# A change to a kernel

A Trainium2 kernel in raw Bass. Each change is traced through the code before it is run; then its result is given, and at the end why.

## The inputs

From the reference program:

~~~python
D_MODEL = 1024
BATCH = 1
SEQ = 512
DEPTH = 1
CHUNK = 64
QBLK = 128
ATT_HEADS = 16
ATT_HEAD_DIM = 64
ATT_WIDTH = ATT_HEADS * ATT_HEAD_DIM
POOL_WINDOWS = (2, 4, 8, 16)
POOL_GROUPS = len(POOL_WINDOWS)
POOL_WIDTH = D_MODEL
POOL_GROUP_DIM = POOL_WIDTH // POOL_GROUPS
SSM_EXPAND = 2
SSM_INNER = SSM_EXPAND * D_MODEL
SSM_HEAD_DIM = 64
SSM_HEADS = SSM_INNER // SSM_HEAD_DIM
SSM_GROUPS = 4
SSM_HEADS_PER_GROUP = SSM_HEADS // SSM_GROUPS
SSM_STATE = 128
SSM_CONV = 4
SSM_CONV_DIM = SSM_INNER + 2 * SSM_GROUPS * SSM_STATE
N_BRANCHES = 3
N_EXPERTS = 16
N_EXPERT_GROUPS = 4
EXPERTS_PER_GROUP = N_EXPERTS // N_EXPERT_GROUPS
TOP_K = 2
EXPERT_DFF = 512
MOE_BLOCK = 256
DEEPNORM_ALPHA = (2 * DEPTH) ** 0.25
DEEPNORM_BETA = (8 * DEPTH) ** -0.25
LN_EPS = 1e-5
RMS_EPS = 1e-6
IN_SPLITS = (ATT_WIDTH, ATT_WIDTH, ATT_WIDTH, ATT_HEADS, POOL_WIDTH,
             SSM_INNER, SSM_CONV_DIM, SSM_HEADS, N_BRANCHES * D_MODEL)
IN_WIDTH = sum(IN_SPLITS)
DEPTH_2 = 2
def setup_inputs(seed=0):
    out = dict(first_inputs(seed))
    for name, value in second_inputs(seed + 1).items():
        if name != "x":
            out[name + "_2"] = value
    return out
def setup_inputs(seed=0):
    import zlib
    import numpy as np
    out = dict(_drawn_inputs(seed))
    spreads = {}
    factors = {'b_forget': 44.68,
     'pool_scale': 3.384,
     'conv_b': 8.0,
     'd_skip': 6.687,
     'ssm_norm_w': 3.836,
     'b_ada': 2.943,
     'ln_ffn_b': 2.697,
     'mla_q_norm_2': 8.0,
     'mla_kv_norm_2': 8.0,
     'ssm_log_dt_2': 61.976,
     'ssm_a_re_2': 64.0,
     'ssm_a_im_2': 55.736,
     'ssm_b_re_2': 64.0,
     'ssm_b_im_2': 64.0,
     'ssm_c_re_2': 64.0,
     'ssm_c_im_2': 64.0,
     'ssm_b_glu_2': 64.0,
     'mlp_b1_2': 8.0,
     'mlp_b2_2': 6.092,
     'mod_mix_b_2': 8.0,
     'mod_ffn_b_2': 5.072,
     'ln_mix_b_2': 3.735,
     'ln_ffn_b_2': 3.889}
    for name, (base, spread) in spreads.items():
        noise = np.random.default_rng([zlib.crc32(name.encode()), seed]).standard_normal(out[name].shape)
        drawn = base * np.exp(spread * noise) if base else spread * noise
        out[name] = __import__('jax').numpy.asarray(drawn.astype(out[name].dtype))
    for name, factor in factors.items():
        out[name] = (out[name] * factor).astype(out[name].dtype)
    return out
~~~

## The kernel

This version passes the check below. Parts that the changes do not touch are left out, as marked.

~~~python
from contextlib import ExitStack, contextmanager
import math
import concourse.bass as bass
from concourse import mybir
# ... lines 5 to 10 stand in the diff
P = 128
D = 1024
KD = D // P
T = 512
TB = T // P
STRIP = 512
FT = STRIP // P
HALF = STRIP // 2
HT = HALF // P
HEADS, HD = 16, 64
G_SSM, R_SSM, P_SSM, N_SSM = 4, 8, 64, 128
SSM_INNER = G_SSM * R_SSM * P_SSM
KG = SSM_INNER // G_SSM // P
KI = SSM_INNER // P
CONV = 4
XBC_TILES = (SSM_INNER + 2 * G_SSM * N_SSM) // P
Q0, K0, V0 = 0, D, 2 * D
F0 = 3 * D
U0 = F0 + HEADS
Z0 = U0 + D
XBC0 = Z0 + SSM_INNER
B0 = XBC0 + SSM_INNER
C0 = B0 + G_SSM * N_SSM
DT0 = XBC0 + XBC_TILES * P
GATE0 = DT0 + G_SSM * R_SSM
IN_WIDTH = GATE0 + 3 * D
POOL_WINDOWS = (2, 4, 8, 16)
PAD = max(POOL_WINDOWS)
NE, EG, DFF = 16, 4, 512
KE = DFF // P
TOP = 2
SPILL = (TOP * T - NE) // P
NBLK = NE + SPILL + 1
ALPHA_1 = 2 ** 0.25
LN_EPS, RMS_EPS = 1e-5, 1e-6
MLA_HEADS, NOPE, ROPE, VD = 8, 128, 64, 128
QL, KVL = 256, 128
GC, STATE = 16, 64
S5_GROUPS = D // GC
S5_TILES = S5_GROUPS * STATE // P
DF2 = 4 * D
K2 = DF2 // P
ALPHA_2 = 4 ** 0.25
NEG = -1e30
ALIGN = 512
TWO_PI = 2 * math.pi
PI_SAFE = 3.1415925
PI_A = 6.28125
PI_B = 0.0019350051879882812
PI_C = TWO_PI - PI_A - PI_B
ROUND = 12582912.0
S5_CHUNK = 8
S5_CHUNKS = T // S5_CHUNK
S5_HALF = S5_CHUNK // 2
VECTORS = [
    ("c", 8), ("b_ada", 48), ("pool_scale", 8), ("conv_b", 24), ("ssm_norm_w", 16), ("ln_mix_g", 8), ("ln_mix_b", 8),
    ("conv_w", 96), ("ln_ffn_g", 8), ("ln_ffn_b", 8), ("c_2", 8), ("mla_kv_norm_2", 1), ("mla_q_norm_2", 2),
    ("mod_mix_b_2", 48), ("mod_ffn_b_2", 48), ("ssm_a_re_2", 32),
    ("mlp_b1_2", 64), ("mlp_b2_2", 16), ("ssm_a_im_2", 32), ("ssm_d_2", 8), ("ssm_b_glu_2", 8),
    ("ln_mix_g_2", 16), ("ln_mix_b_2", 16), ("ln_ffn_g_2", 16), ("ln_ffn_b_2", 16),
]
def vector_places():
    at, places = 0, {}
    for name, rows in VECTORS:
        if at % P + rows > P:
            at += P - at % P
        places[name] = (at, rows)
# ... lines 78 to 107 left out
    def sb(self, name, shape, dt=F32, stack=None):
        row = 4 * math.prod(shape[1:])
        return (stack or self.stack).enter_context(self.nc.sbuf_tensor(name, shape, dt, align_bytes=ALIGN if row >= ALIGN else 32))
# ... lines 111 to 150 left out
def opening_stage(k, plain, xt, xn, qkv):
# ... lines 152 to 157 left out
    with k.stage("opening", "rows_zeroed", "first_rows", "rows_loaded", *(f"x_loaded{b}" for b in range(TB)), "pool_step", "consts_ready",
                 "first_turned", "params_turned", "params_copied", "block_turned", "x_copied", "summed", "mean_ready", "squared", "log_done",
                 "root_done", "scaled", "n_turned", "n_copied", "exp_done", "silu_step", "silu_done", *(f"strip{n}" for n in range(2 * STRIPS)),
# ... lines 161 to 191 left out
        def _(sp):
# ... lines 193 to 201 left out
            load_rows(sp, later_rows, s["rows_loaded"])
# ... lines 203 to 220 left out
        def _(pe):
# ... lines 222 to 226 left out
            def turn_tile(c):
# ... lines 228 to 231 left out
                for b in range(TB):
                    pe.wait_ge(s["scaled"], b + 1)
# ... lines 234 to 268 left out
            for kk in range(KD):
                if kk == KD - 2:
                    pe.wait_ge(s["rows_loaded"], 16 * len(later_rows))
# ... lines 272 to 283 left out
        def _(act):
# ... lines 285 to 302 left out
            for b in range(TB):
                act.wait_ge(s["mean_ready"], b + 1)
# ... lines 305 to 308 left out
            act.activation(rstd[:], var[:], ACT.Ln, scale=1.0 / D, bias=k.eps_ln[:]).then_inc(s["log_done"], 1)
            act.wait_ge(s["log_done"], 1)
            act.activation(rstd[:], rstd[:], ACT.Exp, scale=-0.5).then_inc(s["root_done"], 1)
# ... lines 312 to 339 left out
        def _(dve):
# ... lines 341 to 367 left out
            for b in range(TB):
                dve.wait_ge(s[f"x_loaded{b}"], 16)
                step(dve.tensor_reduce(total[:, b:b + 1], xt[:, b, :], AX.X, ALU.add))
                dve.tensor_scalar(mean[:, b:b + 1], total[:, b:b + 1], -1.0 / D, None, ALU.mult).then_inc(s["mean_ready"], 1)
# ... lines 372 to 375 left out
            dve.wait_ge(s["mean_ready"], TB)
            dve.wait_ge(s["root_done"], 1)
            for b in range(TB):
                dve.wait_ge(s["block_turned"], b + 1)
                dve.tensor_scalar(xt[:, b, :], xt[:, b, :], mean[:, b:b + 1], rstd[:, b:b + 1], ALU.add, ALU.mult).then_inc(s["scaled"], 1)
# ... lines 381 to 455 left out
class SplitProducts:
    SEMS = ("raw_loaded0", "raw_loaded1", "raw_loaded2", "raw_loaded3", "high_done", "low_done", "half_used", "x_high", "x_low")
    PRIMED = ("low_done", "half_used")
    def __init__(self, k, s, sb, parts=None):
# ... lines 460 to 464 left out
    def load(self, sp, n, src, base=0):
# ... lines 466 to 496 left out
    def __init__(self, k, block, s, sb, w, x=None, then=None, x_parts=None, ahead=None, parts=None):
# ... lines 498 to 570 left out
            turn(n)
            if n >= 1:
                weigh(n - 1)
        weigh(n_units - 1)
    def vector(dve, i):
        base = n_units * i
        step = Steps(dve, s["soft_step"], 2 * base)
        def row_max(n):
            b = units[n][1]
            dve.wait_ge(s["scores_done"], 1 + base + n + 1)
            diagonal = ps[:, n % 3, b * P:(b + 1) * P]
            step(dve.tensor_tensor(diagonal, diagonal, k.future_mask[:], ALU.add))
            if n == 0:
                dve.wait_ge(s["exp_done"], 1 + base)
            dve.tensor_reduce(nmax[:, n:n + 1], ps[:, n % 3, 0:(b + 1) * P], AX.X, ALU.max, negate=True).then_inc(s["max_done"], 1)
        def normalise(n):
            b = units[n][1]
            dve.wait_ge(s["exp_done"], 1 + base + n + 1)
            step(dve.reciprocal(rinv[:, n:n + 1], rsum[:, n:n + 1]))
            row = p_tiles[:, n % 3, 0:(b + 1) * P]
            dve.tensor_scalar(row, row, rinv[:, n:n + 1], None, ALU.mult).then_inc(s["probs_done"], 1)
        row_max(0)
        for n in range(n_units):
            if n + 1 < n_units:
                row_max(n + 1)
            normalise(n)
        return step.n
    def scalar(act, i):
        base = n_units * i
        def exponent(n):
            b = units[n][1]
            act.wait_ge(s["max_done"], base + n + 1)
            if n >= 3:
                act.wait_ge(s["turned"], base + n - 2)
            act.activation(p_tiles[:, n % 3, 0:(b + 1) * P], ps[:, n % 3, 0:(b + 1) * P], ACT.Exp, bias=nmax[:, n:n + 1],
                           accum_out=rsum[:, n:n + 1]).then_inc(s["exp_done"], 1)
        def copy_turned(n):
            b = units[n][1]
            act.wait_ge(s["turned"], base + n + 1)
            if n >= 2:
                act.wait_ge(s["weighed"], 1 + base + n - 1)
            act.activation(pt_tiles[:, n % 2, 0:(b + 1) * P], ps[:, 3 + n % 2, 0:(b + 1) * P], ACT.Copy).then_inc(s["turned_copied"], 1)
        exponent(0)
        for n in range(n_units):
            if n + 1 < n_units:
                exponent(n + 1)
            copy_turned(n)
    return tensor, vector, scalar
SOFTMAX = ("scores_done", "exp_done", "probs_done", "turned", "turned_copied", "weighed", "max_done", "soft_step", "o_copied")
def attention_stage(k, o, scratch, parts, halves, spare):
    ps, w_in = k.ps, k.ins["w_in"][0]
    pairs, duals = HEADS // 2, TB
    UNITS = 2 * duals
    MOD_SLOTS, MOD_HALVES = 3, 6
    MOD_STRIPS, MOD_KD = MOD_HALVES // 2, KD // 2
    MOD_TILES = MOD_STRIPS * FT
    GROUP = 32
    mod_matrices = (k.ins["mod_mix_w_2"], k.ins["mod_ffn_w_2"])
    with k.stage("attention", "bias_loaded", "forget_step", "forget_act", "w_high", "w_low", "proj_done", "proj_copied", "v_turned", "v_copied",
                 "f_summed", "f_stored", "dt_copied", "dt_stored", "f_loaded0", "f_loaded1", "mask_ready", "scores_done", "max_done", "exp_done", "inv_done", "probs_done", "turned", "turned_copied",
                 "weighed", "o_copied", "mod_loaded0", "mod_loaded1", "mod_loaded2", "mod_step", "mod_used", "mod_summed",
                 "mod_rows_copied", "mod_turned", "mod_copied", "late_loaded0", "late_loaded1", "late_loaded2", "late_used", "silu_wide", primed=("w_high", "w_low") * 3 + ("proj_done",)) as (block, s, sb):
        raw, mod_w = k.qkv_raw, k.mod_w
        bias = sb("bias", [HEADS, 1])
        f_v, f_e, f_ln, ones, f_sum = (scratch[0:HEADS, j, :] for j in (0, 1, 2, 3, 7))
        qt, kt = sb("qt", [P, 2, T]), sb("kt", [P, 2, T])
        v = sb("v", [P, 2, TB, P])
# ... lines 638 to 644 stand in the diff
        silu_wide = sb("silu_wide", [P, KD, GROUP])
        late = [m.rearrange("p (k n) -> p k n", k=MOD_KD) for m in (spare, k.w[:, 0, KD // 2 * STRIP:], k.w[:, 1, 0:KD // 2 * STRIP])]
        final = pairs - 1
        @block.sync
        def _(sp):
            k.clear(sp)
            def load_mod(m):
                i, j = m // MOD_HALVES, m % MOD_HALVES
                st, half = (j, 0) if i == final else (j // 2, j % 2)
                if m >= MOD_SLOTS:
                    sp.wait_ge(s["mod_used"], m - MOD_SLOTS + 1)
                sp.dma_start(mod_w[m % MOD_SLOTS], half_strip(i, st, half)).then_inc(s[f"mod_loaded{m % MOD_SLOTS}"], 16)
            def half_strip(i, st, half):
                layer, strip_no = i // (pairs // 2), i % (pairs // 2) * MOD_STRIPS + st
                rows = slice(half * MOD_KD * P, (half + 1) * MOD_KD * P)
                w = mod_matrices[strip_no // (3 * D // STRIP)][layer][rows, :]
                return columns(w, strip_no % (3 * D // STRIP) * STRIP)
            def load_forget(i):
                src = k.forget_store[2 * i:2 * i + 2, :].rearrange("(o h) t -> o h t", o=1).to_broadcast([P, 2, T])
                sp.dma_start(f_rows[:, i % 2], src).then_inc(s[f"f_loaded{i % 2}"], 16)
            sp.dma_start(bias[:], k.ins["b_forget"].rearrange("l h -> h l")).then_inc(s["bias_loaded"], 16)
            for j in range(MOD_SLOTS):
                load_mod(j)
            for dst, name in ((k.dt_bias, "dt_bias"), (k.a_log, "a_log")):
                sp.dma_start(dst[:], k.ins[name].rearrange("l h -> h l"), allow_slow_non_contiguous=True).then_inc(k.small_loaded, 16)
            sp.wait_ge(s["dt_copied"], 1)
            sp.dma_start(k.dt_raw, dt).then_inc(s["dt_stored"], 16)
            sp.wait_ge(s["f_summed"], 1)
            sp.dma_start(k.forget_store, f_sum).then_inc(s["f_stored"], 16)
            sp.wait_ge(s["f_stored"], 16)
            load_forget(0)
            load_forget(1)
            for i in range(pairs):
                for j in range(MOD_HALVES):
                    if i >= 1 and i + 1 < pairs and j == MOD_SLOTS:
                        sp.wait_ge(s["max_done"], UNITS * i)
                        load_forget(i + 1)
                    if j == (MOD_SLOTS if i == 0 else 0) and i + 2 < pairs:
                        sp.wait_ge(s["w_low"], 3 * (i + 1))
                        load_qkv(k, sp, i + 2)
                    if i == final - 1 and j == 0:
                        sp.wait_ge(s["w_low"], 3 * pairs)
                        halves.load(sp, 0)
                    if i == final - 1 and j >= MOD_SLOTS:
                        st = j - MOD_SLOTS
                        sp.dma_start(late[st], half_strip(final, st, 1)).then_inc(s[f"late_loaded{st}"], 16)
                    if MOD_SLOTS <= MOD_HALVES * i + j < MOD_HALVES * final + MOD_SLOTS:
                        load_mod(MOD_HALVES * i + j)
            sp.wait_ge(s["late_used"], 1)
            halves.load(sp, 1)
            halves.load(sp, 2)
            sp.wait_ge(s["mod_summed"], pairs)
            halves.load(sp, 3)
            sp.wait_ge(s["dt_stored"], 16)
        @block.tensor
        def _(pe):
            def project(i, j, first, last):
                bank = (4, 5, 7)[j] if i == 0 else 7
                if first == 0:
                    pe.wait_ge(s["w_low"], 3 * i + j + 1)
                    if i > 0 and j == 0:
                        pe.wait_ge(s["v_copied"], i)
                    elif i > 0:
                        pe.wait_ge(s["proj_copied"], 3 * i + j)
                for kk in range(first, last):
                    for n, (w, x) in enumerate(((0, 0), (0, 1), (1, 0))):
                        mm = pe.matmul(ps[:, bank, :], parts[:, j, w, kk, :], k.hp[:, x, kk, :], start=(kk == 0 and n == 0),
                                       stop=(kk == KD - 1 and n == 2))
# ... lines 713 to 719 left out
            def scores(i, b):
# ... lines 721 to 728 left out
                for hh in range(2):
                    unit = UNITS * i + 2 * b + hh
                    pe.matmul(ps[:, unit % 4, b * P:n], eye[:], mask[:], start=False, stop=True).then_inc(s["scores_done"], 1)
# ... lines 732 to 815 left out
        def _(act):
# ... lines 817 to 859 left out
            act.activation(eye[:], k.ident[:], ACT.Copy).then_inc(s["mask_ready"], 1)
            act.activation(mask[:], k.future_mask[:], ACT.Copy, scale=-1.0).then_inc(s["mask_ready"], 1)
# ... lines 862 to 1843 left out
def residual_stage(k, name, halves, x, x_parts, alpha, gate, mod_rows, first, router):
    ps = k.ps
    base, N = halves.first[name], D // HALF
    norm_sems = [f"norm_{x}" for x in TokenNorm.SEMS]
    with k.stage(name, "x_high", "x_low", "x_scaled", "seventh_done", "evicted", "rows_stored", "router_loaded", "wide_ready", *norm_sems) as (block, s, sb):
# ... lines 1849 to 1876 left out
        def _(act):
            k.sums.copy(act, (0, 2))
            def scaled(first, last):
# ... lines 1880 to 1885 left out
            scaled(0, 4)
            halves.high(act, base + 2)
            scaled(4, KD)
# ... lines 1889 to 1892 left out
            act.wait_ge(norm.s["var_ready"], 1)
            act.activation(norm.rstd, norm.rstd, ACT.Ln, bias=k.eps_ln[:]).then_inc(norm.s["log_done"], 1)
            act.wait_ge(norm.s["log_done"], 1)
            act.activation(rstd, norm.rstd, ACT.Exp, scale=-0.5).then_inc(norm.s["root_done"], 1)
# ... lines 1897 to 1936 left out
class Router:
# ... lines 1938 to 1946 left out
    def widen(self, pool, shift, loaded, done):
# ... lines 1948 to 1951 left out
        for first, col in ((0, shift + KD), (SHIFT, shift)):
# ... lines 1953 to 1984 left out
    def load(self, sp, n, h, e=None):
# ... lines 1986 to 2024 left out
def routing_stage(k, m, mod_rows, router):
# ... lines 2026 to 2030 left out
    with k.stage("routing", "consts_ready", "centred", "x_copied", "x_kept", "n_ready", "rows_ready", "rows_loaded", "wide_loaded", "scaled", "x_ready", "y_turned",
                 "y_scaled", "squared", "logits_done", "bias_ready", "var_ready", "log_done", "root_done", "turn_ready", "pair_ready", "pair_turned",
# ... lines 2033 to 2064 left out
        def _(sp):
# ... lines 2066 to 2068 left out
            sp.dma_start(row_pair, mod_rows[0:2, :]).then_inc(s["rows_loaded"], 16)
# ... lines 2070 to 2104 left out
        def _(pe):
# ... lines 2106 to 2137 left out
            pe.wait_ge(s["rows_loaded"], 16)
# ... lines 2139 to 2166 left out
        def _(act):
# ... lines 2168 to 2173 left out
            def affine(c):
                act.wait_ge(s["scaled"], c + 1)
# ... lines 2176 to 2192 left out
            act.wait_ge(s["var_ready"], 1)
            act.activation(var[:], var[:], ACT.Ln, bias=k.eps_ln[:]).then_inc(s["log_done"], 1)
            act.wait_ge(s["log_done"], 1)
            act.activation(root[:], var[:], ACT.Exp, scale=-0.5).then_inc(s["root_done"], 1)
            act.wait_ge(s["root_done"], 1)
# ... lines 2198 to 2224 left out
        def _(dve):
# ... lines 2226 to 2231 left out
            def scaled(c):
                dve.tensor_tensor(k.x[:, c, :], k.x[:, c, :], rstd, ALU.mult).then_inc(s["scaled"], 1)
# ... lines 2234 to 2238 left out
            def centred(c):
                dve.scalar_tensor_tensor(out=k.x[:, c, :], in0=ps[:, 1, :], scalar=-1.0 / D, in1=k.x[:, c, :], op0=ALU.mult,
                                         op1=ALU.add).then_inc(s["centred"], 1)
            scaled(0)
            centred(4)
            centred(5)
            scaled(1)
            centred(6)
            centred(7)
            for c in range(2, KD):
                if c >= 4:
                    dve.wait_ge(s["centred"], c - 3)
                scaled(c)
# ... lines 2252 to 2263 left out
            dve.scalar_tensor_tensor(out=var[:], in0=var[:], scalar=1.0 / D, in1=square[:], op0=ALU.mult, op1=ALU.subtract).then_inc(s["var_ready"], 1)
# ... lines 2265 to 2268 left out
            dve.wait_ge(s["root_done"], 1)
# ... lines 2270 to 2576 left out
def combine_stage(k, m, mod_rows, latent):
    ps = k.ps
    with k.stage("combine", "first_scaled", "added", "vec_step", "mean_ready", "squared", "log_done", "root_done", "normed", "turned",
# ... lines 2580 to 2596 left out
        def _(dve):
            step = Steps(dve, s["vec_step"])
            def normed(b):
                dve.wait_ge(s["root_done"], b + 1)
# ... lines 2601 to 2624 left out
        def _(act):
# ... lines 2626 to 2632 left out
            for b in range(TB):
# ... lines 2634 to 2636 left out
                act.activation(sq, rows[0][:, b, :], ACT.Copy, scale=-1.0 / D, accum_out=mean[:, b:b + 1]).then_inc(s["mean_ready"], 1)
                act.wait_ge(s["mean_ready"], b + 1)
                act.activation(sq, rows[0][:, b, :], ACT.Square, bias=mean[:, b:b + 1], accum_out=var[:, b:b + 1]).then_inc(s["squared"], 1)
                act.wait_ge(s["squared"], b + 1)
                act.activation(root[:, b:b + 1], var[:, b:b + 1], ACT.Ln, scale=1.0 / D, bias=k.eps_ln[:]).then_inc(s["log_done"], 1)
                act.wait_ge(s["log_done"], b + 1)
                act.activation(root[:, b:b + 1], root[:, b:b + 1], ACT.Exp, scale=-0.5).then_inc(s["root_done"], 1)
# ... lines 2644 to 2664 left out
def latent_stage(k, loads, cq, ckv, k_pe, cos, sin):
    ps = k.ps
    half = ROPE // 2
    with k.stage("latent", "freq_ready", "pos_loaded", "h_ready", "pos_ready", "angle_done", "vec_step", "sin_done", "proj_done", "sq_done", "ms_done", "log_done",
                 "root_done") as (block, s, sb):
# ... lines 2670 to 2711 left out
        def _(act):
# ... lines 2713 to 2721 left out
            def invert(j):
                act.wait_ge(s["ms_done"], j + 1)
                act.activation(root[:, j, :], ps[:, 5 + j, :], ACT.Ln, scale=1.0 / NORMS[j][0], bias=k.eps_rms[:]).then_inc(s["log_done"], 1)
                act.wait_ge(s["log_done"], j + 1)
                act.activation(root[:, j, :], root[:, j, :], ACT.Exp, scale=-0.5).then_inc(s["root_done"], 1)
# ... lines 2727 to 2731 left out
        def _(dve):
# ... lines 2733 to 2746 left out
            for j, (_, first, n, norm) in enumerate(NORMS):
                dve.wait_ge(s["root_done"], j + 1)
# ... lines 2749 to 2993 left out
class TokenNorm:
    SEMS = ("sum_ready", "shift_done", "shifted", "d_added", "squared", "q_added", "mean_done", "var_done", "spread", "var_ready", "log_done",
            "root_done", "centred", "normed")
    FIRST = 2 * P
    def __init__(self, k, s, name, bank, sq, d_sum, q_sum):
        self.k, self.x, self.sq, self.d_sum, self.q_sum = k, k.x, sq, d_sum, q_sum
        self.shift, self.mean, self.var = (k.ps[:, bank + j, :] for j in range(3))
        self.s = {x: s[f"{name}_{x}"] for x in self.SEMS}
        self.rstd = d_sum
    def pe_shift(self, pe):
        s = self.s
        pe.wait_ge(s["sum_ready"], 1)
        pe.matmul(self.shift, self.k.ones[:], self.d_sum, start=True, stop=True).then_inc(s["shift_done"], 1)
    def pe_sums(self, pe):
# ... lines 3008 to 3012 left out
        for c in (KD - 2, KD - 1):
            pe.wait_ge(s["shifted"], c + 1)
            mm = pe.matmul(self.mean, ones, self.x[:, c, :], start=False, stop=(c == KD - 1))
            if c == KD - 1:
                mm.then_inc(s["mean_done"], 1)
# ... lines 3018 to 3020 left out
    def act_square(self, act, c):
        s = self.s
        act.wait_ge(s["shifted"], c + 1)
# ... lines 3024 to 3026 left out
    def act_spread(self, act):
        s = self.s
        act.wait_ge(s["mean_done"], 1)
        act.activation(self.q_sum, self.mean, ACT.Square, scale=1.0 / D).then_inc(s["spread"], 1)
    def act_root(self, act):
        s = self.s
        act.wait_ge(s["var_ready"], 1)
        act.activation(self.rstd, self.rstd, ACT.Ln, bias=self.k.eps_ln[:]).then_inc(s["log_done"], 1)
        act.wait_ge(s["log_done"], 1)
        act.activation(self.rstd, self.rstd, ACT.Exp, scale=-0.5).then_inc(s["root_done"], 1)
    def dve_sum(self, dve):
        dve.tensor_tensor(self.d_sum, self.x[:, 0, :], self.x[:, 1, :], ALU.add).then_inc(self.s["sum_ready"], 1)
    def dve_shift(self, dve, c):
# ... lines 3040 to 3042 left out
        dve.scalar_tensor_tensor(out=x, in0=self.shift, scalar=-1.0 / self.FIRST, in1=x, op0=ALU.mult, op1=ALU.add).then_inc(s["shifted"], 1)
    def dve_add(self, dve, c):
        s = self.s
        dve.wait_ge(s["shifted"], c + 1)
        if c >= 2:
            dve.wait_ge(s["d_added"], c - 1)
        before = self.x[:, 0, :] if c == 1 else self.d_sum
# ... lines 3050 to 3055 left out
        before = self.sq[:, 0, :] if c == 1 else self.q_sum
# ... lines 3057 to 3070 left out
    def dve_centre(self, dve, c):
# ... lines 3072 to 3074 left out
        dve.scalar_tensor_tensor(out=x, in0=self.mean, scalar=-1.0 / D, in1=x, op0=ALU.mult, op1=ALU.add).then_inc(s["centred"], 1)
    def dve_var(self, dve):
        s = self.s
        dve.wait_ge(s["var_done"], 1)
        dve.scalar_tensor_tensor(out=self.rstd, in0=self.var, scalar=1.0 / D, in1=self.q_sum, op0=ALU.mult,
                                 op1=ALU.subtract).then_inc(s["var_ready"], 1)
    def dve_scale(self, dve, c):
        s, x = self.s, self.x[:, c, :]
        if c == 0:
            dve.wait_ge(s["root_done"], 1)
        dve.wait_ge(s["centred"], c + 1)
        dve.tensor_tensor(x, x, self.rstd, ALU.mult).then_inc(s["normed"], 1)
class WeightSums:
# ... lines 3088 to 3099 left out
    def form(self, pool, products):
        two, three, right, four = (self.total(n) for n in range(4))
        pool.wait_ge(self.copied, 64)
        for n, (dst, src, behind) in enumerate(((two, self.block(0, 1), 12), (right, self.block(1, 1), 22), (three, right, 54), (four, three, 62))):
            pool.wait_ge(products, behind)
            pool.dma_start(dst, src, accum_op=ALU.add).then_inc(self.formed, 16)
# ... lines 3106 to 3115 left out
def tail_stage(k, layer, w_mix, x_parts, big, divided, ahead, beside, later):
# ... lines 3117 to 3126 left out
    norm_sems = [f"{a}_{x}" for a in ("mix", "ffn") for x in TokenNorm.SEMS]
    with k.stage(name, "high_done", "low_done", "tile_done", "cols_step", "x_scaled", "evicted", "h_done", "x_high", "x_low", "x_ready",
                 "relu_done", "squared", "hidden_high", "hidden_low", "added", "next_high", "next_low",
                 *norm_sems, *S5Parameters.SEMS) as (block, s, sb):
# ... lines 3131 to 3183 left out
        def _(pool):
# ... lines 3185 to 3188 left out
            scale, shift, gate = (k.mod[:, ffn + j * KD:ffn + (j + 1) * KD] for j in (1, 0, 2))
            step(pool.tensor_tensor(vec[:, H_SCALE], g1, scale, ALU.mult))
            step(pool.tensor_tensor(vec[:, H_SHIFT], sh1, scale, ALU.mult))
            step(pool.tensor_tensor(vec[:, H_SHIFT], vec[:, H_SHIFT], shift, ALU.add))
# ... lines 3193 to 3196 left out
            scale, shift = (k.mod[:, mix + 24 + j * KD:mix + 24 + (j + 1) * KD] for j in (1, 0))
            step(pool.tensor_tensor(vec[:, N_SCALE], g2, scale, ALU.mult))
            step(pool.tensor_tensor(vec[:, N_SHIFT], sh2, scale, ALU.mult))
            step(pool.tensor_tensor(vec[:, N_SHIFT], vec[:, N_SHIFT], shift, ALU.add))
# ... lines 3201 to 3385 left out
                norm.dve_centre(dve, 1)
                norm.dve_var(dve)
                norm.dve_centre(dve, 2)
                norm.dve_centre(dve, 3)
                for c in range(KD):
                    norm.dve_scale(dve, c)
                    if c + 4 < KD:
                        norm.dve_centre(dve, c + 4)
                    if c >= 1:
                        x_low(c - 1, parts_before)
                x_low(KD - 1, parts_before)
            low(0)
            low(1)
            for n in range(RES):
                if n + 2 <= RES:
                    low(n + 2)
                if n == RES - 1:
                    low(EXTRA)
                for c in range(2 * n, 2 * n + 2):
                    evict(c)
                    if c >= KD - 2:
                        mix_norm.dve_shift(dve, c)
                if n < RES - 1:
                    mix_norm.dve_pair(dve, n)
            normalise(mix_norm, 0)
            low(EXTRA + 1)
            for n in range(RES, N):
                i, m = of(n)
                if m < UP:
                    square(n)
                if EXTRA + 1 < n + 2 < N:
                    low(n + 2)
                if m < UP:
                    hidden_low(n)
                elif (m - UP) % 2 == 1:
                    if n == N - 1:
                        for j in range(2):
                            dve.wait_ge(s["next_high"], j + 1)
                            ahead.low(dve, j, s["next_low"])
                    add(n)
                    g = (m - UP) // 2
                    if i == STEPS - 1 and g < GROUPS - 1:
                        ffn_norm.dve_pair(dve, g)
                beside.beside(n)
            normalise(ffn_norm, KD)
            for j in range(2, 4):
                dve.wait_ge(s["next_high"], j + 1)
                ahead.low(dve, j, s["next_low"])
def closing_stage(k, layer, w_mix, x_parts, big, divided, sums, out):
    ps, w1 = k.ps, k.ins["mlp_w1_2"][layer]
    mix, ffn = 48 + 24 * layer, 96 + 24 * layer
    RES, STEPS, UP, DOWN = KD // HT, 4, 4, 7
    N = RES + STEPS * (UP + DOWN)
    SECOND_UP = RES + 1
    AHEAD = 3
    HTOK = T // 2
    PAIRS = STEPS * UP
    TURNS = ((1, 1), (1, 2), (1, 3), (2, 1))
    norm_sems = [f"mix_{x}" for x in TokenNorm.SEMS]
    FIRST, BEFORE, SECOND, BEHIND, LEFT, ALL, ACROSS, SIDE = range(8)
    STATIONARY = {PRODUCT_11: BEFORE, PRODUCT_THREE: ALL, PRODUCT_TWO: LEFT, PRODUCT_21: BEHIND, PRODUCT_22: ACROSS, PRODUCT_RIGHT: SIDE,
                  PRODUCT_FOUR: SECOND}
    BANK = {PRODUCT_11: 4, PRODUCT_THREE: 6, PRODUCT_RIGHT: 4, PRODUCT_FOUR: 2, PRODUCT_TWO: 6, PRODUCT_22: 4, PRODUCT_21: 0}
    KEPT = (PRODUCT_FOUR, PRODUCT_21)
    READ = [p for p in range(DOWN) if p not in KEPT]
    PER_STEP = 2 * len(READ)
    def reads(i, q, j):
# ... lines 3453 to 3459 stand in the diff
        q = e[:, 0:4].rearrange("p (c h) t -> p c (h t)", c=2)
        sums_room = sb("sums", [P, 2, T])
        z_late = sb("z_late", [P, 2, 2, STRIP])
        stats, agg = sb("stats", [P, TB, 2, 6]), sb("agg", [P, TB, 2])
        root, nmean, var = sb("root", [P, TB]), sb("nmean", [P, 2]), sb("var", [P, 2])
        vec = k.vec
        mix_norm = TokenNorm(k, s, "mix", 0, r, sums_room[:, 0, :], sums_room[:, 1, :])
        loads = [k.raw_base[slot] for slot in range(4)]
        b1 = k.places["mlp_b1_2"][0] + layer * K2
        gate_mix, gate_ffn = mix + 2 * KD, ffn + 2 * KD
        wide = k.h.rearrange("p c t -> p (c t)")
        gate, gain, shift = (wide[:, j * D:(j + 1) * D] for j in range(3))
        def z(t, half):
            return z_late[:, t - 2, half] if t >= 2 else k.big_plain[:, t, 14 + half, :]
        def z_row(t):
            return z_late[:, t - 2].rearrange("p h n -> p (h n)") if t >= 2 else k.big_plain[:, t, 14:16, :].rearrange("p h n -> p (h n)")
        def total(q, j):
            if q == PRODUCT_THREE:
                return sums_room[:, j, :]
            return z(*{PRODUCT_11: (2 + j, 0), PRODUCT_22: (2 + j, 1), PRODUCT_RIGHT: (j, 0), PRODUCT_TWO: (j, 1)}[q])
        def x_tile(t, half):
            return k.x[:, 4 * half:4 * half + 4, t * P:(t + 1) * P]
        def up(n):
            t = n - RES
            if t < UP + 1:
                return t // UP, t % UP
            block_no, v = divmod(t - UP - 1, DOWN + UP)
            if block_no == STEPS - 1 or v < DOWN or (block_no == STEPS - 2 and v >= DOWN + UP - 1):
                return None
            return (block_no + 1, v - DOWN + 1) if v < DOWN + UP - 1 else (block_no + 2, 0)
        def down(n):
            u = n - RES - UP - 1
            if u >= N - RES - UP - 1 - DOWN:
                return STEPS - 1, u - (N - RES - UP - 1 - DOWN)
            return divmod(u, DOWN + UP)
        def source(n):
            if n < RES:
                return columns(w_mix, n * HALF, HALF)
            if up(n):
                i, m = up(n)
                return columns(w1, i * D + m * HALF, HALF)
            return sums.source(*down(n))
        def raw(n):
            if n < RES or up(n):
                return raw_half(k, n)
            return raw_half(k, n).rearrange("p k n -> p (k n)").rearrange("p (k n) -> p k n", n=STRIP)
        def w_part(n, j):
            return low_half_of(k, n) if j else parts[:, n % 4 // 2, n % 2]
        def strip_part(n, j):
            return w_part(n, j).rearrange("p k n -> p (k n)").rearrange("p (k n) -> p k n", n=STRIP)
        def bank(n, f):
            if n < RES:
                return 2 * n + f
            i, m = up(n)
            return ((4 + 2 * m) % 8 if i == 0 else 6) + f
        def hidden(which, v):
            at = 2 * (which - 1)
            return big[:, v, at:at + 2, :].rearrange("p c (h t) -> p (c h) t", t=HTOK)
        def hidden_slice(m, v):
            return big[:, v, m // 2:14:2, m % 2 * HTOK:(m % 2 + 1) * HTOK]
        def tiles_to(n):
            return HT * (n + 1)
        @block.sync
        def _(sp):
            k.clear(sp)
            sp.dma_start(k.gate_row.rearrange("o (c p) -> p (o c)", p=P), k.mod[:, gate_ffn:gate_ffn + KD], allow_slow_non_contiguous=True).then_inc(s["gate_stored"], 16)
            for n in range(4, N):
                sp.wait_ge(s["tile_done"], tiles_to(n - 4))
                sp.dma_start(raw(n), source(n)).then_inc(k.raw_loaded[n % 4], 16)
                if n == N - DOWN + 3:
                    sp.wait_ge(s["gate_stored"], 16)
                    sp.dma_start(gate, k.gate_row.to_broadcast([P, D])).then_inc(s["gate_loaded"], 16)
# ... lines 3532 to 3544 stand in the diff
            g1, sh1 = (k.cols[:, k.places[x][0] + layer * KD:k.places[x][0] + (layer + 1) * KD] for x in ("ln_mix_g_2", "ln_mix_b_2"))
            b2 = k.cols[:, k.places["mlp_b2_2"][0] + layer * KD:k.places["mlp_b2_2"][0] + (layer + 1) * KD]
            scale, shift_f, gate_f = (k.mod[:, ffn + j * KD:ffn + (j + 1) * KD] for j in (1, 0, 2))
            step(pool.tensor_tensor(vec[:, H_SCALE], g1, scale, ALU.mult))
            step(pool.tensor_tensor(vec[:, H_SHIFT], sh1, scale, ALU.mult))
            step(pool.tensor_tensor(vec[:, H_SHIFT], vec[:, H_SHIFT], shift_f, ALU.add))
            step(pool.tensor_scalar(vec[:, X_SCALE], g1, ALPHA_2, None, ALU.mult))
            step(pool.tensor_tensor(vec[:, ROOM], b2, gate_f, ALU.mult))
            step(pool.tensor_scalar(vec[:, X_SHIFT], sh1, ALPHA_2, None, ALU.mult))
            step(pool.tensor_tensor(vec[:, X_SHIFT], vec[:, X_SHIFT], vec[:, ROOM], ALU.add))
            pool.wait_ge(s["x_copied"], 2 * TB)
            for n, (first, half, done) in enumerate(((2, 0, "x_late0"), (0, 0, "x_early0"), (0, 1, "x_early1"), (2, 1, "x_late1"))):
# ... lines 3557 to 3565 stand in the diff
                pool.wait_ge(s[f"shifted{t}"], 16)
        @block.tensor
        def _(pe):
            def three(n, f, kk, x):
                for j, (w, v) in enumerate(((0, 0), (0, 1), (1, 0))):
                    mm = pe.matmul(ps[:, bank(n, f), :], w_part(n, w)[:, kk, f * P:(f + 1) * P], x[:, v, kk, :],
                                   start=(kk == 0 and j == 0), stop=(kk == KD - 1 and j == 2))
                return mm
            def products(n, x):
                for f in range(HT):
                    if n > SECOND_UP:
                        i, m = up(n)
                        if UP * i + m >= UP:
                            pe.wait_ge(s["relu_done"], HT * (UP * i + m - 1) + f + 1)
                        if i > 0 and m == 1:
                            pe.wait_ge(s["z_step"], reads(i - 1, PRODUCT_TWO, f))
                    for kk in range(KD):
                        mm = three(n, f, kk, x)
                    mm.then_inc(s["tile_done"], 1)
            def down_three(n, i, q, j, kt):
                for a, (v, w) in enumerate(((0, 0), (1, 0), (0, 1))):
                    mm = pe.matmul(ps[:, BANK[q] + j, :], hidden(STATIONARY[q], v)[:, kt, j * P:(j + 1) * P], strip_part(n, w)[:, kt, :],
                                   start=(kt == 0 and a == 0 and (q not in KEPT or i == 0)),
                                   stop=(kt == 3 and a == 2 and (q not in KEPT or i == STEPS - 1)))
                return mm
            def room(i, q, j):
                if q == PRODUCT_11:
                    if i > 0:
                        pe.wait_ge(s["z_step"], reads(i - 1, PRODUCT_22, j))
                    if i == 1:
                        pe.wait_ge(s["x_copied"], 2 * TB - 2)
                    if i == 2:
                        pe.wait_ge(s["x_copied"], 2 * TB)
                elif q == PRODUCT_THREE:
                    pe.wait_ge(s["relu_done"], HT * min(UP * (i + 1) + 1, PAIRS))
                elif q not in KEPT:
                    pe.wait_ge(s["z_step"], reads(i, {PRODUCT_RIGHT: PRODUCT_11, PRODUCT_TWO: PRODUCT_THREE, PRODUCT_22: PRODUCT_RIGHT}[q], j))
            def down_products(n):
                i, q = down(n)
                pe.wait_ge(s["relu_done"], HT * UP)
                for j in range(2):
                    room(i, q, j)
                    for kt in range(4):
                        pe.wait_ge(s["hidden_low"], UP * i + kt + 1)
                        mm = down_three(n, i, q, j, kt)
                    mm.then_inc(s["tile_done"], 1)
            def first_two(n):
                i, q = down(n)
                for v in range(2):
                    pe.wait_ge(s["low_done"], n + v + 1)
                    for j in range(2):
                        room(i, q + v, j)
                        for kt in range(3):
                            pe.wait_ge(s["hidden_low"], UP * i + kt + 1)
                            down_three(n + v, i, q + v, j, kt)
                pe.wait_ge(s["hidden_low"], UP * i + 4)
                for v in range(2):
                    for j in range(2):
                        down_three(n + v, i, q + v, j, 3).then_inc(s["tile_done"], 1)
            def turn(g):
                t, half = g // 2, g % 2
                if g >= 2:
                    pe.wait_ge(s["x_copied"], g - 1)
                for c in range(4):
                    mm = pe.transpose(ps[:, 4 + g % 2, c * P:(c + 1) * P], k.x[:, 4 * half + c, t * P:(t + 1) * P], k.ident[:])
                mm.then_inc(s["x_turned"], 1)
            for n in range(RES):
# ... lines 3633 to 3661 left out
        def _(act):
# ... lines 3663 to 3739 left out
            def root_of(t, variance, scale):
                if t < 2:
                    act.wait_ge(s["var_ready"], t + 1)
                else:
                    act.wait_ge(s["mean_ready"], t - 1)
                act.activation(root[:, t:t + 1], variance, ACT.Ln, scale=scale, bias=k.eps_ln[:]).then_inc(s["log_done"], 1)
                act.wait_ge(s["log_done"], t + 1)
                act.activation(root[:, t:t + 1], root[:, t:t + 1], ACT.Exp, scale=-0.5).then_inc(s["root_done"], 1)
            act.wait_ge(s["x_early0"], 32)
            act.wait_ge(s["x_early1"], 32)
            room = e[:, 0:4].rearrange("p v t -> p (v t)")
            for t in range(2):
                act.activation(room, z_row(t), ACT.Copy, scale=-1.0 / D, accum_out=nmean[:, t:t + 1]).then_inc(s["mean_done"], 1)
                act.wait_ge(s["mean_done"], t + 1)
                act.activation(room, z_row(t), ACT.Square, bias=nmean[:, t:t + 1], accum_out=var[:, t:t + 1]).then_inc(s["var_ready"], 1)
# ... lines 3755 to 3757 left out
            for t in range(2):
                act.wait_ge(s["centred"], t + 1)
                act.activation(z_row(t), z_row(t), ACT.Copy, scale=root[:, t:t + 1]).then_inc(s["rooted"], 1)
        @block.vector
        def _(dve):
# ... lines 3763 to 3765 left out
            joined, scale_step = (Steps(dve, s[x]) for x in ("joined", "scaled"))
            end = Steps(dve, s["last_step"])
# ... lines 3768 to 3803 left out
            def join(dst, src, op):
                joined(dve.tensor_tensor(both(dst), both(dst), both(src), op))
            def gate_of(half):
                return gate[:, half * STRIP:(half + 1) * STRIP]
            def scaled(q):
# ... lines 3809 to 3813 left out
            def mean(t):
                end.after(end.n)
                dve.bn_aggr(agg[:, t, :], stats[:, t].rearrange("p h n -> p (h n)")).then_inc(s["mean_ready"], 1)
            def take(q, n):
                dve.wait_ge(s["tile_done"], tiles_to(n))
                at = BANK[down(n)[1]]
                joined(dve.tensor_tensor(both(q), both(q), ps[:, at:at + 2, :], ALU.add))
            def last_step(n):
                i, p = down(n)
                if p in READ[:3]:
# ... lines 3824 to 3829 left out
                    else:
                        join(PRODUCT_RIGHT, PRODUCT_THREE, ALU.add)
                        join(PRODUCT_TWO, PRODUCT_RIGHT, ALU.subtract)
                        dve.wait_ge(s["gate_loaded"], 16)
                        scaled(PRODUCT_11)
                elif p == PRODUCT_FOUR:
                    take(PRODUCT_RIGHT, n)
                    scaled(PRODUCT_RIGHT)
                elif p == PRODUCT_TWO:
                    take(PRODUCT_TWO, n)
                    scaled(PRODUCT_TWO)
                    take(PRODUCT_22, n)
                elif p == PRODUCT_22:
                    take(PRODUCT_22, n)
                    scaled(PRODUCT_22)
                    dve.wait_ge(s["x_late0"], 32)
                    dve.wait_ge(s["rows_loaded"], 32)
                else:
# ... lines 3848 to 3852 left out
                    dve.wait_ge(s["x_late1"], 32)
# ... lines 3854 to 3857 left out
                    for t in range(2):
                        dve.wait_ge(s["var_ready"], t + 1)
                        dve.scalar_tensor_tensor(out=z_row(t), in0=z_row(t), scalar=nmean[:, t:t + 1], in1=gain, op0=ALU.add, op1=ALU.mult).then_inc(s["centred"], 1)
                    for t in range(2, TB):
                        last_norm(t)
            def last_norm(t):
                dve.wait_ge(s["mean_ready"], t - 1)
                end(dve.scalar_tensor_tensor(out=z_row(t), in0=z_row(t), scalar=agg[:, t, 0:1], in1=gain, op0=ALU.subtract, op1=ALU.mult))
                dve.wait_ge(s["root_done"], t + 1)
                dve.scalar_tensor_tensor(out=z_row(t), in0=z_row(t), scalar=root[:, t:t + 1], in1=shift, op0=ALU.mult, op1=ALU.add).then_inc(s["row_ready"], 1)
# ... lines 3868 to 3890 left out
            for n in range(RES, N):
# ... lines 3892 to 3901 left out
                else:
                    i, p = down(n)
                    if i == STEPS - 1:
                        last_step(n)
# ... lines 3906 to 3922 left out
class S5Parameters:
    SEMS = ("dt_loaded", "b_loaded", "exp_done", "vec_step", "part_ready", "part_stored")
# ... lines 3925 to 3928 left out
    def __init__(self, k, sb):
        J, C = S5_TILES, S5_CHUNK
# ... lines 3931 to 4078 left out
class S5Responses:
    SEMS = ("d_loaded", "zeroed", "vec_step", "c_turned", "c_copied", "x_out", "v_loaded")
    PART = S5_PART
    def __init__(self, k, par, room, sb):
        J = S5_TILES
# ... lines 4084 to 4127 left out
    def vector(self, dve, tab):
# ... lines 4129 to 4131 left out
        eye = k.ident[S5_LAST, P - GC:P].rearrange("p (g j c) -> p g j c", g=1, j=1).to_broadcast([P - 96, 2, J, GC])
        step(dve.tensor_tensor(self.d_row[S5_LAST], self.d_row[S5_LAST], eye, ALU.mult))
# ... lines 4134 to 4160 left out
def s5_stage(k, tab, par, resp, u, g, g_parts, parts, raw):
    ps = k.ps
    J, C, JQ = S5_TILES, S5_CHUNK, S5_PART
# ... lines 4164 to 4610 left out
        sb = lambda n, shape: k.sb(n, shape, stack=branch)
# ... lines 4612 to 4701 left out
~~~

## The check

Each version is built for the chip and then run in the instruction-level simulator with its race detector on. The run must end, and the outputs must be finite and agree with the reference within bounds. A version can fail by a data race, a semaphore race, a deadlock, NaN or inf, wrong values, a read of memory that it has not written, or a refusal by the build. The simulator fills memory that was never written with NaN and refuses most reads of bytes that still belong to an earlier tile. The race detector takes semaphore waits and drains, with what follows from them, as order. Queue order serves between TensorE's matmuls and transposes, except in the row-tile case below; on another engine it does not order a compute instruction's write after an earlier compute instruction's read, whatever the distance. It also counts as data races, when nothing orders them, two engines on one PSUM bank and 32-partition quadrant, reads included; two matmuls from different row tiles of one tiling mode into one bank and quadrant; and two Pool instructions in which different Q7 cores both read or both write the same 16 partitions, the cores being counted from each operand's start partition. A wait on an engine's compute instruction covers its earlier compute instructions. Most reads of SBUF or PSUM bytes last written under another tensor's name are refused, padding included.

## Change 1, to the kernel above

~~~diff
--- before.py
+++ after.py
@@ -5,6 +5,7 @@
 F32 = mybir.dt.float32
 I32 = mybir.dt.int32
 F32R = mybir.dt.float32r
+BF16 = mybir.dt.bfloat16
 ALU = mybir.AluOpType
 ACT = mybir.ActivationFunctionType
 AX = mybir.AxisListType
@@ -638,7 +639,7 @@
         p_tiles, pt_tiles, vt = scratch[:, 0:4, :], scratch[:, 4:6, :], scratch[:, 6, :]
         f_rows = sb("f_rows", [P, 2, 2, T])
         dt = scratch[DT_ROW:GATED, 7, :]
-        eye, mask = sb("eye", [P, P], F32R), sb("mask", [P, P], F32R)
+        eye, mask = sb("eye", [P, P], BF16), sb("mask", [P, P], BF16)
         nmax, rsum, rinv = sb("nmax", [P, UNITS]), sb("rsum", [P, UNITS]), sb("rinv", [P, UNITS])
         mod_sum = sb("mod_sum", [P, 2, MOD_STRIPS, STRIP])
         mod_rows = sb("mod_rows", [MOD_STRIPS * GROUP, 2, HALF])
@@ -3453,7 +3454,7 @@
         return PER_STEP * i + 2 * READ.index(q) + j + 1
     with k.stage("closing", "high_done", "low_done", "tile_done", "cols_step", "x_scaled", "evicted", "h_done", "x_high", "x_low", "x_ready",
                  "relu_done", "squared", "comb_step", "combined", "hidden_high", "hidden_low", "z_step", "x_turned", "x_copied", "gate_stored",
-                 "gate_loaded", "rows_loaded", "joined", "scaled", "x_late0", "x_early0", "x_early1", "x_late1", "centred", "rooted", "shifted0", "shifted1", "mean_done", "var_ready", "mean_ready", "log_done", "root_done", "last_step", "row_ready", "stored", *norm_sems) as (block, s, sb):
+                 "gate_loaded", "rows_loaded", "joined", "scaled", "x_late0", "x_early0", "x_early1", "x_late1", "centred", "rooted", "shifted0", "shifted1", "mean_done", "var_ready", "mean_ready", "log_done", "root_done", "last_step", "row_ready", "stored", "laid", *norm_sems) as (block, s, sb):
         parts = divided
         h_parts = k.hp2
         r, e = sb("r", [P, 2, T]), sb("e", [P, 8, HTOK])
@@ -3532,13 +3533,15 @@
                 if n == N - DOWN + 4:
                     for dst, src in ((gain, k.ins["ln_ffn_g_2"][layer:layer + 1]), (shift, k.ins["ln_ffn_b_2"][layer:layer + 1])):
                         sp.dma_start(dst, src.to_broadcast([P, D])).then_inc(s["rows_loaded"], 16)
+            sp.wait_ge(s["rows_loaded"], 32)
+            for j in range(2):
+                sp.dma_start(out[0, j * P:(j + 1) * P, :], shift).then_inc(s["laid"], 16)
             for j in range(2):
                 sp.wait_ge(s["row_ready"], j + 1)
                 sp.dma_start(out[0, (2 + j) * P:(3 + j) * P, :], z_row(2 + j)).then_inc(s["stored"], 16)
-            for j in range(2):
-                sp.wait_ge(s[f"shifted{j}"], 16)
-                sp.dma_start(out[0, j * P:(j + 1) * P, :], z_row(j)).then_inc(s["stored"], 16)
-            sp.wait_ge(s["stored"], 16 * TB)
+            sp.wait_ge(s["shifted0"], 16)
+            sp.wait_ge(s["shifted1"], 16)
+            sp.wait_ge(s["stored"], 32)
         @block.gpsimd
         def _(pool):
             step = Steps(pool, s["cols_step"])
@@ -3557,9 +3560,10 @@
                 pool.wait_ge(s["scaled"], 2 * n + 2)
                 for t in (first, first + 1):
                     pool.dma_start(z(t, half).rearrange("p (c n) -> p c n", n=P), x_tile(t, half), accum_op=ALU.add).then_inc(s[done], 16)
+            pool.wait_ge(s["laid"], 32)
             for t in range(2):
                 pool.wait_ge(s["rooted"], t + 1)
-                pool.dma_start(z_row(t), shift, accum_op=ALU.add).then_inc(s[f"shifted{t}"], 16)
+                pool.dma_start(out[0, t * P:(t + 1) * P, :], z_row(t), accum_op=ALU.add).then_inc(s[f"shifted{t}"], 16)
             for done in ("x_late0", "x_early0", "x_early1", "x_late1"):
                 pool.wait_ge(s[done], 32)
             for t in range(2):
~~~

### Trace

1. The diff, hunk by hunk:
   - Hunk 1 adds the name `BF16`.
   - Hunk 2 turns `eye` and `mask` of the attention stage, [128, 128], from F32R into BF16.
   - Hunk 3 adds semaphore `laid` to the closing stage.
   - Hunk 4 (sync): SP waits `rows_loaded` at 32 and writes `shift` into `out` rows 0 to 255, incrementing `laid`. The plain stores of `z_row(0)` and `z_row(1)` go. The final waits become `shifted0`, `shifted1` and `stored` at 32.
   - Hunk 5 (gpsimd): Pool waits `laid` at 32. The accumulating DMAs now add `z_row(t)` into `out[0, t*P:(t+1)*P, :]` instead of adding `shift` into `z_row(t)`.

2. Allocation of `eye` and `mask`. `sb` computes `row = 4 * math.prod(shape[1:])` = 512, so both keep 512-byte alignment. Each now holds 256 bytes per partition, so each shrinks. The call form `sb(name, shape, dt)` is the one F32R used. Both are written whole, as [128, 128], by ACT before use, so no unwritten byte of them is read by the matmul.

3. Writers. `act.activation(eye[:], k.ident[:], ACT.Copy)` and `act.activation(mask[:], k.future_mask[:], ACT.Copy, scale=-1.0)` each increment `mask_ready`. ScalarE computes in fp32 and may write a 2-byte type into SBUF; the narrow-write trouble that the Trainium skill's PSUM page describes concerns PSUM destinations only. There is no `accum_out`, so no low-precision sum is formed.

4. Can bf16 spoil the values? The identity holds 0 and 1, both exact. `NEG = -1e30`, the apparent mask constant, becomes about +1e30 after the scale. bf16 has the exponent range of fp32, so the value stays finite with a relative error near 0.4 percent. The term 0 x 1e30 is 0, and the product 1 x 1e30 lands on the future entries only; the kept entries receive zero exactly. The future entries are swamped either way, and their exponential is 0 whether the constant is 1e30 or 1.002e30. The definition of `future_mask` is left out, but a pair of 0 and a huge constant is consistent with its printed use as an additive mask in `row_max`.

5. Legality of the matmul. `pe.matmul(ps[:, unit % 4, b * P:n], eye[:], mask[:], start=False, stop=True)` has both operands in BF16, so there is no mixed fp32 and bf16 pair. The output is fp32 PSUM; with 128 moving columns, n - b*P is 128. It joins a group opened by other matmuls. Accumulation adds fp32 outputs into PSUM by `has_written` bits, which the input type does not touch. With `start=False` nothing is cleared. The contraction still covers 128 partitions, so its row tile is as before. It follows the score matmuls on one TensorE queue, in program order.
   Units for i=0 are 0, 1, ..., 7 on banks 0, 1, 2, 3, 0, ...; for i=3 they start at 24 on bank 0; for i=7 the last is 63 on bank 3. None of this moves, and `scores_done` still rises by one per unit. Any further use of `eye` or `mask` in lines 732 to 859 is left out.

6. Semaphore budget. The closing list held 40 names plus 14 norm names, 54; it now holds 55. The core has 256, of which some are reserved, and the tail stage uses 17 + 28 + 6 = 51. Two adjacent stages together stay below the limit. How the stage helper hands them out is left out.

7. Does `rows_loaded` at 32 mean that `shift` has landed? Two DMAs increment it by 16 each at `n == N - DOWN + 4`. N = 4 + 4 * 11 = 48, so n = 45, inside `range(4, N)`. The total is exactly 32, so only both completions meet it. The DVE waits for the same 32. No other printed increment touches it, and no smaller wait on it is printed in this stage.

8. The new SP writes. j=0 writes `out[0, 0:128, :]` and j=1 writes `out[0, 128:256, :]`, each [128, 1024] from `shift`, which is `wide[:, 2D:3D]`, [128, 1024]. Shapes match. Rows 2 and 3 of the later loop cover 256 to 511, which are disjoint. The source is read by DMA while DVE reads `shift` in `last_norm`: both reads. Does anything write `shift` afterwards? The removed accumulate only read it, and `last_norm` writes `z_row(t)` for t=2,3 in `z_late`. The printed end of the stage has no writer of `shift`.

9. The order between lay and add. An accumulating DMA reads its destination and writes it later, and the Trainium skill's DMA page says that an earlier DMA's full semaphore must be awaited first. Pool runs `pool.wait_ge(s["laid"], 32)`, while the two lays give 16 + 16 = 32. The value 32 cannot be reached with either lay unfinished. Both adds come behind this wait, so t=0 adds into rows 0 to 127 only after the lay of those rows landed, and t=1 likewise. The DRAM bytes are therefore written before the accumulate reads them.

10. The source of the add. ACT scales `z_row(t)` by `root[:, t:t + 1]` and increments `rooted`; Pool waits t + 1, so 1 and then 2. ACT's order makes the second count include the first. `z_row(0)` and `z_row(1)` are `big_plain[:, t, 14:16, :]`, flattened to [128, 1024]. They were stored by an SP DMA into the same `out` rows before, and a cast DMA is refused on HWDGE, so source and destination types agree. Accumulation is issued from GpSimd, as that page requires. Each destination element is named once.

11. Are accumulates from SBUF into DRAM legal? The DMA page ties accumulation to SWDGE and speaks of destinations in HBM and in SBUF alike. A row of 1024 elements is below the 2048 CCE element count. The access patterns have dim 0 as partitions and a contiguous last dim.

12. Values. Before: `z = z*root`, then `z += shift`, then store. Now: `out = shift`, then `out += z*root`. This is the same single fp32 addition of the same operands.

13. Deadlock? SP reaches the lays after its load loop; that loop's last wait is `tile_done` at `tiles_to(43)`, which does not depend on Pool's last block. Pool waits for `laid`, which SP issues without waiting for Pool. Only afterwards does SP wait for `row_ready`, `shifted0` and `shifted1`. `row_ready` comes from DVE on `root_done` and `mean_ready`; the printed lines do not make it need Pool's adds into `out`. Pool's earlier x adds stand before the `laid` wait, so `x_late1` is not held up. No cycle.

14. Final waits. `stored` now receives 2 x 16 = 32, and SP waits 32. `shifted0` and `shifted1` each receive 16, awaited by SP and by Pool. `laid` is awaited by Pool, whose adds SP awaits through `shifted`. Every write of `out` has landed at the end. The removed wait before the plain store went together with that store.

15. Weighing. No fault was found. The riskiest new access is the accumulating DMA into `out`; `pool.wait_ge(s["laid"], 32)` closes it, with `rooted` closing its source. The remaining doubt is an unseen use of `eye` or `mask` beside an F32R operand, or a builder check on bf16. The forecast is a pass.

Verdict before the run: it passes the check (chance of passing: 87 in 100).

### Result

The version passed the check. It also gave the right result on a Trainium2 chip.

## Why change 1 passed

A near version failed with a semaphore race:

~~~text
SemaphoreRace: SP (I-21000) increments semaphore 214:closing_stored from 32 to 48 and is not ordered after Pool (I-21036)'s wait for it >= 32, which can be met by SP (I-20997) (incremented it to 16), SP (I-20998) (incremented it to 32) and also by SP (I-20998) (incremented it to 32) and this update: on hardware the wait may pass after either.
~~~

From that version to this one:

~~~diff
--- before.py
+++ after.py
@@ -3455,5 +3455,5 @@
     with k.stage("closing", "high_done", "low_done", "tile_done", "cols_step", "x_scaled", "evicted", "h_done", "x_high", "x_low", "x_ready",
                  "relu_done", "squared", "comb_step", "combined", "hidden_high", "hidden_low", "z_step", "x_turned", "x_copied", "gate_stored",
-                 "gate_loaded", "rows_loaded", "joined", "scaled", "x_late0", "x_early0", "x_early1", "x_late1", "centred", "rooted", "shifted0", "shifted1", "mean_done", "var_ready", "mean_ready", "log_done", "root_done", "last_step", "row_ready", "stored", *norm_sems) as (block, s, sb):
+                 "gate_loaded", "rows_loaded", "joined", "scaled", "x_late0", "x_early0", "x_early1", "x_late1", "centred", "rooted", "shifted0", "shifted1", "mean_done", "var_ready", "mean_ready", "log_done", "root_done", "last_step", "row_ready", "stored", "laid", *norm_sems) as (block, s, sb):
         parts = divided
         h_parts = k.hp2
@@ -3536,5 +3536,5 @@
             sp.wait_ge(s["rows_loaded"], 32)
             for j in range(2):
-                sp.dma_start(out[0, j * P:(j + 1) * P, :], shift).then_inc(s["stored"], 16)
+                sp.dma_start(out[0, j * P:(j + 1) * P, :], shift).then_inc(s["laid"], 16)
             for j in range(2):
                 sp.wait_ge(s["row_ready"], j + 1)
@@ -3542,5 +3542,5 @@
             sp.wait_ge(s["shifted0"], 16)
             sp.wait_ge(s["shifted1"], 16)
-            sp.wait_ge(s["stored"], 16 * TB)
+            sp.wait_ge(s["stored"], 32)
         @block.gpsimd
         def _(pool):
@@ -3561,5 +3561,5 @@
                 for t in (first, first + 1):
                     pool.dma_start(z(t, half).rearrange("p (c n) -> p c n", n=P), x_tile(t, half), accum_op=ALU.add).then_inc(s[done], 16)
-            pool.wait_ge(s["stored"], 32)
+            pool.wait_ge(s["laid"], 32)
             for t in range(2):
                 pool.wait_ge(s["rooted"], t + 1)
~~~

The riskiest place is rows 0 to 255 of `out`, which are now written twice: SP lays `shift` there, then Pool adds `z_row(t)` with `accum_op=ALU.add`. The Trainium skill's DMA page says an accumulate reads its destination and writes it later, and that the earlier DMA's semaphore must be awaited. `pool.wait_ge(s["laid"], 32)` does that. Only the two lays increment `laid`, 16 each, so 32 means both landed.

The near version used `stored` for the lays and had Pool wait for `stored` at 32. SP's next stores, of `z_row(2)` and `z_row(3)`, also add 16 each to `stored`, behind `row_ready` and behind neither Pool's wait nor the lays' completion. The message names that increment, from 32 to 48, as unordered after Pool's wait and able to help meet it. By the DMA page, engines of a later DMA may finish first, so the count can fill with a lay unfinished; the add could then read or lose bytes (not run on a chip). The rule comes from the message and that page.

In the passing version `stored` counts only those two later stores, and SP alone waits for 32. The adds' sources wait on `rooted`, and SP waits for `shifted0` and `shifted1`, so the adds have landed at the end.

The trace in hindsight. The forecast was right. Step 9 decided it: `laid` reaches 32 only with both lays complete; step 14 recounts `stored` rightly.

Step 4 is false in "whether the constant is 1e30 or 1.002e30" and "relative error near 0.4 percent": bf16 spacing at 2^99 is 2^92, so 1e30 rounds to about 1.0003e30, an error near 0.03 percent. Its claim that the future entries' exponential is 0 rests on left-out lines, since the sign is flipped by `scale=-1.0` and the attention exponent is not printed.

Steps 5 and 6 leave other uses of `eye` and `mask` and the semaphore helper unseen. The result settles those, and the doubts over bf16 operands and the accumulate from SBUF into DRAM, in simulator and on chip.

To carry over. When a plain DMA is made to prepare bytes that an accumulating DMA on another queue then adds to, check that the count awaited between them is made up of the preparing DMAs' increments, and that any later DMA's increment of the same semaphore is ordered after that wait or after those increments.
